# A change to a kernel

A Trainium2 kernel in raw Bass. Each change is traced through the code before it is run; then its result is given, and at the end why.

## The inputs

From the reference program:

~~~python
D_MODEL = 2048
BATCH = 1
SEQ = 256
DEPTH = 2
EXPAND = 2
D_INNER = EXPAND * D_MODEL
PLE_DIM = 256
N_MIXERS = 2
POOL_WINDOWS = (2, 4, 8, 16)
N_POOL_GROUPS = len(POOL_WINDOWS)
POOL_GROUP_DIM = D_INNER // N_POOL_GROUPS
LRU_HEADS = 16
LRU_BLOCK = D_INNER // LRU_HEADS
CONV_WIDTH = 4
LRU_C = 8.0
RMS_EPS = 1e-6
N_POOL_LAYERS = (DEPTH + 1) // 2
N_LRU_LAYERS = DEPTH // 2
MLA_HEADS = 8
MLA_NOPE = 128
MLA_ROPE = 64
MLA_QK = MLA_NOPE + MLA_ROPE
MLA_V = 128
MLA_Q_RANK = 512
MLA_KV_RANK = 512
MLA_WIDTH = MLA_HEADS * MLA_V
ROPE_THETA = 10000.0
Q_BLOCK = 128
SGU_GROUPS = 8
SGU_CHUNK = 128
SGU_WIDTH = 1024
SGU_GROUP_DIM = SGU_WIDTH // SGU_GROUPS
GLA_HEADS = 4
GLA_DK = 128
GLA_DV = 256
GLA_GATE_RANK = 16
GLA_TAU = 16.0
GLA_CHUNK = 128
GLA_WIDTH = GLA_HEADS * GLA_DV
N_BRANCH = 3
BRANCH_WIDTH = 1024
EPS = 1e-6
IN_COLS = sum(IN_SIZES)
IN_SPLITS = tuple(int(c) for c in np.cumsum(IN_SIZES)[:-1])
_drawn_inputs = setup_inputs
def setup_inputs(seed=0):
    out = dict(first_inputs(seed))
    for name, value in second_inputs(seed + 1).items():
        if name != "x":
            out[name + "_2"] = value
    return out
def setup_inputs(seed=0):
    import zlib
    import numpy as np
    out = dict(_drawn_inputs(seed))
    spreads = {}
    factors = {'conv_b': 3.203,
     'lru_ba': 8.0,
     'lru_bx': 8.0,
     'g_ple_in': 3.72,
     'norm_g_2': 8.0,
     'mla_cq_norm_2': 8.0,
     'mla_ckv_norm_2': 8.0,
     'mla_w_uq_2': 3.654,
     'mla_q_norm_2': 8.0,
     'mla_k_norm_2': 8.0,
     'sgu_v_norm_2': 8.0,
     'sgu_b_s_2': 8.0,
     'gla_w_a2_2': 5.455,
     'gla_b_a_2': 8.0,
     'gla_o_norm_2': 8.0}
    for name, (base, spread) in spreads.items():
        noise = np.random.default_rng([zlib.crc32(name.encode()), seed]).standard_normal(out[name].shape)
        drawn = base * np.exp(spread * noise) if base else spread * noise
        out[name] = __import__('jax').numpy.asarray(drawn.astype(out[name].dtype))
    for name, factor in factors.items():
        out[name] = (out[name] * factor).astype(out[name].dtype)
    return out
~~~

## The kernel

This version passes the check below. Parts that the changes do not touch are left out, as marked.

~~~python
from contextlib import ExitStack
import numpy as np
import concourse.bass as bass
from concourse import mybir
P = 128
HALF = P // 2
T = 256
D = 2048
DI = 4096
ND = D // P
NI = DI // P
PLE = 256
NP_ = PLE // P
UNIT_TILES = 8
UNIT = UNIT_TILES * P
SLOTS = 4
LOOKAHEAD = SLOTS - 1
BANKS = 4
# ... lines 19 to 39 left out
TAPS = 4
HEADS = 16
A_HEADS, NOPE, ROPE, RANK = 8, 128, 64, 512
# ... lines 43 to 53 left out
class Product:
    def __init__(self, depth, operand):
        self.depth, self.operand = depth, operand
class Stage:
    def __init__(self, name, products, turns, readers):
        self.name, self.products, self.turns, self.readers = name, products, turns, readers
# ... lines 60 to 66 left out
        self.width = len(products)
        ends = {p.first_tile + p.depth for p in products}
        ends |= {(u + 1) * UNIT_TILES for u in range(self.units)}
        self.marks = sorted(ends)
        self.n_banks = BANKS
# ... lines 72 to 77 stand in the diff
        if self.fed:
            return NEXT_BANKS[((i - 2) * self.width + j) % ALL_BANKS]
        if self.name == "plain":
            return PLAIN_BANKS[j % ALL_BANKS]
        if self.name == "wo":
            return WO_BANKS[i * self.width + j]
        return (self.bank0 + i * self.width + j) % self.n_banks
    def last_unit(self, i, j):
        whole = self.by_token or self.by_rows and i == 0
# ... lines 87 to 92 stand in the diff
    def link(self, eng, ins):
        ins.then_inc(self.sem, 1)
        self.steps += 1
        eng.wait_ge(self.sem, self.steps)
# ... lines 97 to 105 left out
def wait(eng, sem, value):
    if value > 0:
        eng.wait_ge(sem, value)
# ... lines 109 to 130 left out
def build(nc, weights, x_in, x_first_in, p_in, channels, inv_counts, tables, positions, w_a2, w_s, b_s, x_scratch,
          out):
    with ExitStack() as ctx:
        def sb(name, shape, dt=F32, into=ctx):
            return into.enter_context(nc.sbuf_tensor(name, shape, dt))
        def sem(name):
            return ctx.enter_context(nc.semaphore(name))
        raw = sb("raw", [P, SLOTS, UNIT])
        w_hi = sb("w_hi", [P, SLOTS, UNIT], F32R)
# ... lines 140 to 143 left out
        val = sb("val", [P, 4, T])
# ... lines 145 to 147 left out
        rstd_x = sb("rstd_x", [P, T])
# ... lines 149 to 168 left out
        def place(name, at, shape, dt=F32):
            with ExitStack() as over:
                if at:
                    sb(f"under_{name}", [P, int(at * 256)], F32, over)
                return sb(name, shape, dt, over)[:]
        inner, wide = place("inner", 0, [P, NI, 2 * T], F32R), place("wide", 64, [P, NI, T])
        o_buf, x_buf = wide[:, 0:ND, :], wide[:, ND:NI, :]
        gated = place("gated", 0, [P, ND, T])
# ... lines 177 to 182 stand in the diff
        gqk, g_v = place("gqk", 0, [P, 8, T]), place("g_v", 8, [P, 2, 1024])
        g_x, g_e = place("g_x", 16, [P, 4, T]), place("g_e", 20, [P, 4, T])
        g_d = [place("g_d0", 16, [P, 4, T]), place("g_d1", 20, [P, 4, T])]
        b_cum, g_q = place("b_cum", 24, [P, 4, T]), place("g_q", 28, [P, 4, T])
        wa2 = place("wa2", 56, [P, 512])
        g_o, g_a = place("g_o", 96, [P, 8, T]), place("g_a", 104, [P, 3, P])
        g_sq, g_rstd = place("g_sq", 105.5, [P, 2, T]), place("g_rstd", 107.5, [P, T])
# ... lines 190 to 213 left out
        banks = ctx.enter_context(nc.psum_tensor("banks", [P, BANKS, 2 * T], F32))
        ms_bank = ctx.enter_context(nc.psum_tensor("ms_bank", [P, 2 * T], F32))
        pm = ctx.enter_context(nc.psum_tensor("pm", [P, 3, 2 * T], F32))
        raw_in = [sem(f"raw_in{s}") for s in range(SLOTS)]
        hi_done, lo_done, pe_mark = sem("hi_done"), sem("lo_done"), sem("pe_mark")
        dve_read, act_read = sem("dve_read"), sem("act_read")
        act_ready, res_ready = sem("act_ready"), sem("res_ready")
        pool_done, tile_split = sem("pool_done"), sem("tile_split")
# ... lines 222 to 244 left out
            sem("gla_out"), sem("gla_sq"), sem("gla_normed"))
        att_qsq, att_rsq, att_qms, att_root, att_diag, att_spread, att_krstd, att_read, att_rep, att_roped = (
            sem("att_qsq"), sem("att_rsq"), sem("att_qms"), sem("att_root"), sem("att_diag"),
# ... lines 248 to 253 stand in the diff
        q_turned, q_cleared, q_moved, att_scores, att_max, att_exp, att_probs, att_turned, att_pt, att_o, att_done = (
            sem("q_turned"), sem("q_cleared"), sem("q_moved"), sem("att_scores"), sem("att_max"), sem("att_exp"),
            sem("att_probs"), sem("att_turned"), sem("att_pt"), sem("att_o"), sem("att_done"))
# ... lines 257 to 261 left out
        def col(name, m, n=1):
            c = COLUMN[name]
            return chan[:, c + m:c + m + n]
        from_xs = lambda turn, k: xs[:, k, :]
        from_inner = lambda turn, k: inner[:, k, :]
        stages = []
        def stage(name, products, turns, signals, count=None, readers=None):
            s = Stage(name, products, turns, readers or "D" * len(products))
            s.layer = layer
            s.counts = {}
            s.signals, s.count = signals, count or turns * len(products)
            s.n_banks = {"lru": LRU_BANKS, "squared": ALL_BANKS, "plain": ALL_BANKS}.get(name, BANKS)
            s.by_rows = s.fed or name == "wo" or name == "squared" and layer == 1
            stages.append(s)
        for layer in range(2):
            if layer == 0:
                stage("window", [Product(ND, from_xs) for _ in range(4)], NI // 4, "p")
                stage("pooled", [Product(8, lambda turn, k: inner[:, turn * 8 + k, :])
                                 for _ in range(8)], NI // 8, "")
                stage("silu", [Product(ND, from_xs) for _ in range(4)], NI // 4, "t q p")
            else:
                stage("conv", [Product(ND, from_xs) for _ in range(4)], NI // 4, "t q p")
                lru = []
                for h in range(4):
                    lru += [Product(2, lambda turn, k, h=h: inner[:, turn * 8 + 2 * h + k, :])
# ... lines 287 to 293 stand in the diff
            stages[-1].counts = {"t": ND, "q": ND, "p": ND - 2}
        for layer in (2, 3):
            by_token = lambda depth, x: [Product(4 * depth // 2, x) for _ in range(2)]
            four = lambda: [Product(ND, from_xs) for _ in range(4)]
            stage("gqk", four(), 2, "")
            stage("rope_k", [Product(ND, from_xs)], 1, "")
# ... lines 300 to 316 left out
        COUNTED = {"t": act_ready, "q": res_ready, "p": pool_done}
        unit0 = bank0 = mark0 = 0
        read0 = {"D": 0, "A": 0}
        base = dict.fromkeys(COUNTED, 0)
        for s in stages:
            bank0 = 0 if s.name in ("lru", "squared", "plain") else bank0
            s.unit0, s.bank0, s.base = unit0, bank0, dict(base)
            s.mark0, s.read0 = mark0, dict(read0)
            unit0 += s.turns * s.units
# ... lines 326 to 332 stand in the diff
        n_units = unit0
        assert n_units == weights.shape[0], (n_units, weights.shape)
        norms = {}
        for l in range(2):
            for which in ("enter", "out", "ple", "gate"):
# ... lines 338 to 356 left out
        def product_end(s, i, j):
            p = s.products[j]
            if s.by_token:
                return i * len(s.marks) + (s.mark0 + len(s.marks))
            if s.fed and i < 2:
                return s.mark0 + 2 * len(s.marks)
            if s.by_rows and i == 0:
                return s.mark0 + len(s.marks)
            return i * len(s.marks) + (s.mark0 + s.marks_to(p.first_tile + p.depth))
        def q_scale_of(tb, h):
            at = h // 4 * 8 + tb * 4 + h % 4
# ... lines 368 to 375 stand in the diff
            b, half = s.bank(i, j), slice(T, 2 * T) if s.fed and i == 1 else slice(0, T)
# ... lines 377 to 382 stand in the diff
                j -= 1
                if j < 0:
                    i, j = i - 1, s.width - 1
# ... lines 386 to 426 left out
        def _(sp):
            def load(n, slot):
                if n >= n_units:
                    return
                wait(sp, lo_done, n - SLOTS + 1)
                sp.dma_start(raw[:, slot, :], weights[n]).then_inc(raw_in[slot], 16)
# ... lines 433 to 436 left out
            def store(i, j0, j1):
                s = stages[-1]
                sp.wait_ge(*read_of(s, i, j1 - 1))
                m = slice(i * 4 + j0, i * 4 + j1)
                sp.dma_start(out[:, m, :], x_buf[:, m, :]).then_inc(out_done, 16)
# ... lines 442 to 452 left out
            sp.wait_ge(out_done, 16 * (s.turns + 3))
        @block.tensor
        def _(pe):
            def products(s, i, ready, after, side):
                tile = 0
                for j, p in enumerate(s.products):
                    bank = product_bank(s, i, j)
                    held = occupant(s, i, j)
                    if held is not None:
                        pe.wait_ge(*read_of(*held))
                    k = 0
                    while k < p.depth:
                        u, c = divmod(p.first_tile + k, UNIT_TILES)
                        n = min(p.depth - k, UNIT_TILES - c)
                        slot = (s.unit0 + u) % SLOTS
                        unit = i * s.units + (s.unit0 + u + 1)
                        if c == 0:
                            pe.wait_ge(hi_done, unit)
                        for t in range(n):
                            if ready is not None:
# ... lines 473 to 478 stand in the diff
                            pe.wait_ge(root_ready, norms[s.layer, SETTLED[s.layer, s.name, i, u]] + 1)
                            settle(slot, n - 1, p.operand(i, k)[:, 0:P])
                        if c == 0:
                            if side is not None:
                                side.run(at_unit(s, i, u) - 1)
                            pe.wait_ge(lo_done, unit)
# ... lines 485 to 491 stand in the diff
                        after[1]()
            def settle(slot, tile, moving):
                for _ in range(2):
                    nc.tensor.matmul(ms_bank[:, T:T + P], w_hi[:, slot, tile * P:(tile + 1) * P], moving,
                                     start=True, stop=True, skip_group_check=True)
            def four_runs(w):
                return w.rearrange("p (g c f) -> p c g f", c=4, f=4)
            def mix_sums_turned(c, cb):
                block_ = c * MIX_BLOCKS + cb
                pe.wait_ge(mix_added, 4 * block_ + 4)
                wait(pe, merged_ready, 2 * block_)
# ... lines 503 to 510 left out
            def token_products(s, i, side):
                for j in range(2):
                    held = occupant(s, i, j)
                    if held is not None:
                        pe.wait_ge(*read_of(*held))
                depth, per_unit = s.units * UNIT_TILES // 4, UNIT_TILES // 4
                for u in range(s.units):
                    slot, unit = (s.unit0 + i * s.units + u) % SLOTS, i * s.units + (s.unit0 + u + 1)
# ... lines 519 to 550 left out
            def first_unit(s, operand, ready, tile_of):
# ... lines 552 to 570 left out
                ins.then_inc(pe_mark, 1)
            def first_turn(s, operand, ready, after_unit):
                for j in range(4):
                    held = occupant(s, 0, j)
                    if held is not None:
                        pe.wait_ge(*read_of(*held))
                width = 8 if s.fed else 4
                for u in range(s.units * width // 4):
                    slot = (s.unit0 + u) % SLOTS
# ... lines 580 to 586 left out
                    if led:
                        pe.wait_ge(x_hi, 2 * s.layer * ND + 1)
                        for half in (slice(0, T), slice(T, 2 * T)):
                            for c, (k, j) in enumerate(tile_of):
                                bank, w = product_bank(s, j // 4, j % 4), slice(c * P, (c + 1) * P)
                                nc.tensor.matmul(bank, w_hi[:, slot, w], operand[:, k, half],
                                                 start=(j < 4 and half.start == 0), stop=False,
                                                 skip_group_check=True)
                            if half.start == 0:
                                ready(0)
                    for c, (k, j) in enumerate([] if led else tile_of):
# ... lines 598 to 603 stand in the diff
                                         skip_group_check=True)
                    settled = s.name == "window" and u == 2
                    if s.name == "window" and u == 15:
                        pe.wait_ge(root_ready, norms[0, "enter"] + 1)
                        settled = True
                    if s.name == "gate" and u == 0:
# ... lines 610 to 620 left out
                    for c, (k, j) in enumerate(tile_of):
                        bank, w = product_bank(s, j // 4, j % 4), slice(c * P, (c + 1) * P)
                        ins = nc.tensor.matmul(bank, w_lo[:, slot, w], operand[:, k, 0:T], start=False,
                                               stop=(k == s.products[0].depth - 1), skip_group_check=True)
                    ins.then_inc(pe_mark, 1)
# ... lines 626 to 635 left out
            def token_column(source):
                for tb in range(2):
                    ins = nc.tensor.matmul(ms_bank[:, T + tb:T + tb + 1], source[:, tb * P:(tb + 1) * P],
                                           tab[:, TABLE["ident"]][:, 0:1], start=(tb == 0), stop=(tb == 1),
                                           skip_group_check=True)
                ins.then_inc(tok_ready, 1)
            def latent_norms(c):
                yield 16
                pe.wait_ge(tok_read, 2 * c + 1)
                pe.wait_ge(pool_done, ends[c + 2, "latent"]["p"])
# ... lines 646 to 786 left out
            def attention_output(c, h):
# ... lines 788 to 792 left out
                nc.tensor.matmul(pm[:, 2, P:T], v1, probs_t[:, T:T + P], start=False, stop=True,
                                 skip_group_check=True).then_inc(att_o, 1)
# ... lines 795 to 822 left out
            feeds = 0
# ... lines 824 to 891 left out
        def _(sc):
# ... lines 893 to 994 left out
            def root(l, which, width=D, eps=eps_col):
# ... lines 996 to 998 left out
                nc.scalar.activation(rms[:], ms_bank[:, 0:T], ACT.Sqrt, scale=D / width,
                                     bias=eps).then_inc(root_ready, 1)
# ... lines 1001 to 1064 left out
            def attention(c):
# ... lines 1066 to 1084 left out
                for r in range(2):
                    yield 75 + 2 * r
                    sc.wait_ge(att_spread, 2 * c + r + 1)
                    for b in range(2):
                        at = 4 * r + 2 * b
                        nc.scalar.activation(k_rstd[:, at:at + 2, :].rearrange("p a b -> p (a b)"),
                                             pm[:, b, :], ACT.Copy).then_inc(att_krstd, 1)
                for h in range(A_HEADS + 2):
                    g = c * A_HEADS + h
                    if h >= 2:
                        yield 80 + 3 * h
                        sc.wait_ge(att_o, g - 1)
                        nc.scalar.activation(q_buf[:, h - 2, :], pm[:, 2, 0:T], ACT.Copy).then_inc(att_done, 1)
                    yield 81 + 3 * h if h else 80
                    if 1 <= h <= A_HEADS:
                        sc.wait_ge(att_turned, g)
                        nc.scalar.activation(probs_t[:], pm[:, 1, 0:3 * P], ACT.Copy).then_inc(att_pt, 1)
                    if h < A_HEADS:
                        sc.wait_ge(att_max, g + 1)
                        for tb in range(2):
                            span = slice(0, P) if tb == 0 else slice(P, 3 * P)
                            nc.scalar.activation(probs[h % 2][:, span], att_s[h % 2][:, span], ACT.Exp,
                                                 scale=q_scale_of(tb, h),
                                                 bias=s_bias[:, h % 2, tb:tb + 1],
# ... lines 1109 to 1112 left out
            sc.dma_start(chan[:, 0:ND], channels[:, 0:ND]).then_inc(gain_in, 16)
            fetch_x(2)
            sc.wait_ge(mean_made, 1)
# ... lines 1116 to 1121 stand in the diff
                    if s.name != "gate" and 0 < feeds < 5:
                        gate_root(feeds // 2 - 1)
                        for m in (ND - 2, ND - 1):
                            scale_gated(feeds // 2 - 1, m)
                    fed_turn(s, feeds, f"g_pre{l}" if l < 2 and s.name != "gate" else f"g_ple_in{l}" if l < 2 else
                             f"norm_g{l - 2}")
                    feeds += 1
                if s.name == "conv":
                    sc.dma_start(x_scratch, x_buf).then_inc(x_saved, 16)
                if s.name == "pooled":
                    nc.scalar.activation(tiny[:, 1, :], col("lru_L", 0, NI), ACT.Abs).then_inc(decay_e, 1)
                    sc.wait_ge(decay_e, 1)
                    nc.scalar.activation(tiny[:, 0, :], tiny[:, 1, :], ACT.Exp, scale=-1.0).then_inc(decay_e, 1)
# ... lines 1135 to 1137 left out
                if s.name == "gqk":
                    sc.wait_ge(pe_mark, s.mark0)
# ... lines 1140 to 1143 left out
                def head(i, h):
                    m = i * 8 + 2 * h
                    t = i * 4 + h
                    for j in range(4):
                        sc.wait_ge(pe_mark, product_end(s, i, 6 * h + j))
                        if j == 0:
                            wait(sc, lru_y, t - 1)
                        nc.scalar.activation(lru_act[h % 2][:, j, :], product_bank(s, i, 6 * h + j), ACT.Tanh, scale=0.5,
                                             bias=half_b[:, j // 2, m + j % 2:m + j % 2 + 1])\
# ... lines 1153 to 1160 left out
                def head_root(i, h):
# ... lines 1162 to 1164 left out
                    nc.scalar.activation(m_, m_, ACT.Sqrt, scale=1.0 / 16).then_inc(lru_root, 1)
                def turn(i):
                    for u in range(s.units):
                        n_ = s.unit0 + u + LOOKAHEAD
# ... lines 1169 to 1174 stand in the diff
                                head(i, h)
                            elif q == 1:
                                if i or h:
                                    for j in range(2):
                                        tanh_z(*((i, h - 1) if h else (i - 1, 3)), j)
                            elif q == 2:
                                head_decay(i, h)
                            elif q == 3:
# ... lines 1183 to 1188 stand in the diff
                                sc.wait_ge(pe_mark, product_end(s, i_, j))
                                nc.scalar.activation(gated[:, m, :], product_bank(s, i_, j), ACT.Copy)\
                                    .then_inc(act_read, 1)
                                if j == 13:
                                    hi_tiles(feeds, f"g_ple_in{l}", 1)
                                    split_hi(n_, n_ % SLOTS, used_before(s, i, u))
                                continue
                            if s.name == "squared":
                                sc.wait_ge(pe_mark, product_end(s, i_, j))
                                wait(sc, pool_done, m + (s.base["p"] - 3))
                                nc.scalar.activation(o_buf[:, m, :], product_bank(s, i_, j), ACT.Copy,
                                                     scale=col(f"g_post{l}", m))
# ... lines 1201 to 1205 left out
                            if s.name == "latent":
                                sc.wait_ge(*read_of(s, i_, j))
                                nc.scalar.activation(latent[:, m, 0:T], val[:, j % 4, :], ACT.Copy,
                                                     scale=col(("cq_g%d" if m < 4 else "ckv_g%d")
                                                               % (l - 2), m % 4)).then_inc(act_ready, 1)
                            if s.name == "ub" and m:
                                gelu_tanh(m - 1)
                            if s.name == "mix_gate":
                                sc.wait_ge(pe_mark, product_end(s, i_, j))
                                if s.block == s.branch == j == 0:
                                    sc.wait_ge(tok_read, 2 * (l - 2) + 1)
                                    sc.wait_ge(pool_done, s.base["p"])
                                elif s.branch == 1:
                                    sc.wait_ge(*read_of(stages[n - 1], 0, j))
                                else:
                                    wait(sc, mix_added, 4 * mix_block(s) + (j + 1 if s.branch else j - 1))
                                nc.scalar.activation(gate_of(j), product_bank(s, i_, j), ACT.Tanh,
                                                     scale=tok_half[:, j:j + 1]).then_inc(act_read, 1)
# ... lines 1224 to 1227 left out
                            if s.name == "gate" and m == 4:
                                sc.wait_ge(scaled, l * ND + 1)
                                for a, source in ((0, x_buf), (1, o_buf)):
                                    nc.scalar.activation(lead[:, a, :], source[:, 0, :], ACT.Copy,
                                                         scale=col("norm_g0" if l else "g_pre1", 0)).then_inc(lead_ready, 1)
                            if s.name in ("silu", "za", "zc", "zb"):
                                sc.wait_ge(*read_of(s, i_, j))
                                wait(sc, pool_done, m + (s.base["p"] - 3))
                                nc.scalar.activation(act[:, j % 4, :], val[:, j % 4, :], ACT.Tanh,
                                                     scale=0.5).then_inc(act_ready, 1)
# ... lines 1238 to 1244 left out
                        if s.name == "squared" and i == 0 and u == 6:
                            sc.wait_ge(res_ready, s.base["q"])
                            sc.dma_start(x_buf, x_scratch if l else x_in).then_inc(x_loaded, 16)
                            sc.dma_start(p_raw[:], p_in[l]).then_inc(p_loaded, 16)
                        if s.name == "squared" and i == 1 and u == 3:
                            sc.wait_ge(p_loaded, 16 * (l + 1))
                            sc.wait_ge(pe_mark, s.mark0)
                            nc.scalar.activation(xs[:, ND - NP_:ND, 0:T], p_raw[:], ACT.Copy).then_inc(p_hi, 1)
# ... lines 1253 to 1264 left out
                        if s.name == "wo" and l == 2 and i and u == 3:
                            for c in ((0, 1, 2), (3,), (4,))[i - 1]:
                                hi_tiles(5, "norm_g1", c)
                            if i < 3:
# ... lines 1269 to 1274 stand in the diff
                        m = block_ % MIX_BLOCKS * 4 + 2 * half
                        nc.scalar.activation(merged[:, m:m + 2, 0:T],
                                             turned_bank(half).rearrange("p (a b) -> p a b", a=2), ACT.Copy)\
                            .then_inc(merged_hi, 1)
                def tanh_z(i, h, j):
                    z = i * 8 + 2 * h + j
                    sc.wait_ge(*read_of(named[1, "lru"], i, 6 * h + 4 + j))
                    wait(sc, pool_done, z + (named[1, "lru"].base["p"] - 1))
                    nc.scalar.activation(act[:, j, :], act[:, 2 + j, :], ACT.Tanh, scale=0.5)\
                        .then_inc(act_ready, 1)
                def gate_tanh(m):
                    sc.wait_ge(*read_of(s, m // 4, m % 4))
                    nc.scalar.activation(act[:, m % 4, :], val[:, m % 4, :], ACT.Tanh,
                                         scale=0.5).then_inc(act_ready, 1)
                def last_tap(m):
                    sc.wait_ge(*read_of(s, m // 4, m % 4))
                    if m == ND:
                        sc.wait_ge(x_saved, 16)
                    nc.scalar.activation(wide[:, m, :], taps_in[:, m % 2, PAD:], ACT.Identity,
                                         scale=col(f"conv_w{TAPS - 1}", m), bias=col("conv_b", m))\
                        .then_inc(act_ready, 1)
                def gelu_tanh(m):
                    sc.wait_ge(inner_ready, gelus + m + 1)
                    a = act[:, m % 4, :] if s.name == "ub" else act[:, 2 * (m % 2):2 * (m % 2) + 2, :]
# ... lines 1299 to 1304 stand in the diff
                    gate_tanh(ND - 1)
                    nc.scalar.activation(power[:, 5:6], eps_col, ACT.Sqrt)
                if s.name == "ub":
                    gelu_tanh(7)
                if s.name in ("uq", "ub"):
                    gelus += 4 if s.name == "uq" else 8
# ... lines 1311 to 1314 left out
        def _(ve):
# ... lines 1316 to 1322 left out
            def product(s, i, j):
                ve.wait_ge(pe_mark, product_end(s, i, j))
                return product_bank(s, i, j)
# ... lines 1326 to 1330 left out
            def gate_norm(l):
                ve.wait_ge(root_ready, norms[l, "gate"] + 1)
# ... lines 1333 to 1566 left out
            def softmax_start(c, h):
                g, s_, slot = c * A_HEADS + h, att_s[h % 2], h % 2
# ... lines 1569 to 1586 left out
            def softmax_end(c, h):
                g, p_, slot = c * A_HEADS + h, probs[h % 2], h % 2
# ... lines 1589 to 1674 left out
            def window_split(m):
                a = act[:, m % 4, :]
                ve.wait_ge(pool_done, m + (stages[0].base["p"] + 1))
                link(nc.vector.scalar_tensor_tensor(out=a, in0=a, scalar=1.0 / POOL_WINDOWS[m // 8],
                                                    in1=win[:, m % 4, PAD:], op0=ALU.mult, op1=ALU.subtract))
# ... lines 1680 to 1686 stand in the diff
            for n, s in enumerate(stages):
                l = s.layer
                if n and s.name not in ("pooled", "lru", "squared", "uq", "uk", "uv", "mix_gate", "mix_branch", "wo"):
                    wait(ve, pool_done, s.base["p"])
                if s.fed:
                    if s.name != "gate" and 0 < feeds < 5:
# ... lines 1693 to 1699 left out
                def first(i, j):
                    m = i * s.width + j
                    if s.name == "conv" and m >= 2:
                        ve.wait_ge(res_ready, m + (s.base["q"] - 1))
                    v = val[:, j % 4, :]
                    if s.name == "plain":
                        if s.readers[j] == "D" and j < 11:
                            read_plain(j)
                    elif s.name == "window":
                        wait(ve, pool_done, m + (s.base["p"] - 3))
# ... lines 1710 to 1719 stand in the diff
                        nc.vector.tensor_tensor(v, product(s, i, j), rstd_x[:], ALU.mult)\
                            .then_inc(dve_read, 1)
                    elif s.name == "mix_gate":
                        return
                    elif s.name == "mix_branch":
                        ve.wait_ge(*read_of(stages[n - 1], 0, j))
                        if s.branch == 0:
                            wait(ve, mix_turned, mix_block(s))
                        nc.vector.scalar_tensor_tensor(
                            out=gate_of(j) if s.branch else sums_of(j), in0=gate_of(j), scalar=1.0,
                            in1=product(s, i, j), op0=ALU.add, op1=ALU.mult).then_inc(dve_read, 1)
                    elif s.by_token:
# ... lines 1732 to 1734 left out
                        if s.name == "vb" and m >= 2:
                            ve.wait_ge(res_ready, m + (s.base["q"] - 1))
# ... lines 1737 to 1744 left out
                        nc.vector.tensor_scalar(dest, product(s, i, j), tok_rstd[:, at + j:at + j + 1], None,
                                                ALU.mult).then_inc(dve_read, 1)
                    elif s.name in ("rope_k", "gqk", "uq", "uk"):
                        source = product(s, i, j)
                        dest = {"rope_k": ka, "gqk": gqk, "uq": q_buf, "uk": k_buf}[s.name]
                        dest = dest if s.name == "rope_k" else dest[:, m, :]
# ... lines 1751 to 1759 stand in the diff
                            .then_inc(dve_read, 1)
                def second(i, j):
                    m = i * s.width + j
                    v, a = val[:, j % 4, :], act[:, j % 4, :]
                    if s.name == "window":
                        window_split(m)
                    elif s.name == "mix_branch" and s.branch:
                        ve.wait_ge(*read_of(s, i, j))
                        nc.vector.tensor_tensor(sums_of(j), sums_of(j), gate_of(j), ALU.add).then_inc(mix_added, 1)
                    elif s.name == "conv":
                        x_, o_ = taps_in[:, j % 2, :], wide[:, m, :]
                        ve.wait_ge(act_ready, m + (s.base["t"] + 1))
# ... lines 1772 to 1779 left out
                    elif s.name == "latent":
                        ve.wait_ge(act_ready, m + (s.base["t"] + 1))
# ... lines 1782 to 1786 left out
                    elif s.name in ("silu", "za", "zc", "zb"):
                        y = {"silu": wide, "za": q_buf, "zc": g_o, "zb": s_mix}[s.name]
                        ve.wait_ge(act_ready, m + (s.base["t"] + 1))
# ... lines 1790 to 1797 left out
                    elif s.name == "gate":
                        ve.wait_ge(act_ready, m + (s.base["t"] + 1))
# ... lines 1800 to 1894 left out
                def turn(i):
                    for u in range(s.units):
# ... lines 1897 to 1960 left out
                        if s.name == "wo" and l == 2 and i and u == 4:
                            for c in ((0, 1, 2), (3,), (4,))[i - 1]:
                                lows(5, "norm_g1", c)
# ... lines 1964 to 1971 stand in the diff
                    gelus += s.count
                if s.name == "ub":
                    gelu(s, 6)
                    gelu(s, 7)
                    gelus += s.count
# ... lines 1977 to 1980 left out
        def _(gp):
            link = lambda ins: pool_chain.link(gp, ins)
            def split(dest, source):
                link(nc.gpsimd.tensor_copy(dest[:, 0:T], source))
                nc.gpsimd.tensor_tensor(dest[:, T:2 * T], source, dest[:, 0:T].bitcast(F32),
                                        ALU.subtract).then_inc(pool_done, 1)
            def gla(c):
                for n in range(2 * G_HEADS):
                    yield scored_at(n) - 4
                    if n == 0:
                        gp.wait_ge(*read_end(named[c + 2, "gv"]))
# ... lines 1992 to 1994 left out
                    gp.wait_ge(gla_decay, c * 2 * G_HEADS + n + 1)
                    h, half = divmod(n, 2)
                    for t in range(4):
                        m = 1 << (4 * half + t)
                        if t == 0:
                            gp.wait_ge(gla_q, c * 2 * G_HEADS + n + 1)
# ... lines 2001 to 2039 left out
            feeds = 0
            for n, s in enumerate(stages):
# ... lines 2042 to 2048 left out
                if s.name == "latent":
                    if l == 2:
                        gp.wait_ge(rope_done, 2)
                    link(nc.gpsimd.memset(acc_kv[:], 0.0))
                if s.name in ("squared", "gate", "latent"):
                    before_ = {"squared": "out", "gate": "gate", "latent": "cq"}
                    wait(gp, ms_ready, norms[l, before_[s.name]])
                    link(nc.gpsimd.memset(acc[:], 0.0))
                def post(i, j, group=None):
# ... lines 2058 to 2060 left out
                    wait(gp, pool_done, m + s.base["p"])
                    if s.name == "window":
                        x_ = win[:, j % 4, :]
                        gp.wait_ge(*read_of(s, i, j))
                        wait(gp, tile_split, m - 3)
# ... lines 2066 to 2073 left out
                        nc.gpsimd.tensor_tensor(start, start, inv_count[:, group, :], ALU.mult).then_inc(pool_done, 1)
                    elif s.name in ("silu", "za", "zc", "zb"):
                        gp.wait_ge(res_ready, m + (s.base["q"] + 1))
                        first_tile = {"za": 0, "zb": 8, "zc": 16}.get(s.name)
                        split(inner[:, m, :] if s.name == "silu" else y_abc[:, m + first_tile, :],
                              act[:, j % 4, :])
                    elif s.name == "latent":
                        gp.wait_ge(*read_of(s, i, j))
                        a, sum_ = val[:, j % 4, :], (acc if m < 4 else acc_kv)[:]
                        link(nc.gpsimd.tensor_tensor(sq[:], a, a, ALU.mult))
                        nc.gpsimd.tensor_tensor(sum_, sum_, sq[:], ALU.add).then_inc(pool_done, 1)
                        gp.wait_ge(pool_done, m + (s.base["p"] + 1))
                    elif s.name == "conv":
# ... lines 2087 to 2093 stand in the diff
                        gp.wait_ge(res_ready, m + (s.base["q"] + 1))
                        a = gated[:, m, :]
                        link(nc.gpsimd.tensor_tensor(sq[:], a, a, ALU.mult))
                        nc.gpsimd.tensor_tensor(acc[:], acc[:], sq[:], ALU.add).then_inc(pool_done, 1)
                        gp.wait_ge(pool_done, m + (s.base["p"] + 1))
                def turn(i):
                    if s.name == "lru":
                        for h in range(4):
                            t, m = i * 4 + h, i * 8 + 2 * h
                            gate_ = lru_act[h % 2][:, 2:4, :]
                            gp.wait_ge(lru_gated, t + 1)
                            b_ = lru_act[h % 2][:, 0:2, :]
                            gp.wait_ge(lru_root, t + 1)
# ... lines 2107 to 2120 left out
                def split_z(t):
                    for j in range(2):
                        z = 2 * t + j
                        wait(gp, pool_done, z + named[1, "lru"].base["p"])
                        gp.wait_ge(res_ready, z + (named[1, "lru"].base["q"] + 1))
                        split(inner[:, z, :], act[:, j, :])
                def gelu_inner(m):
# ... lines 2128 to 2130 left out
                    gp.wait_ge(*read_of(s, *divmod(m, s.width)))
                    wait(gp, res_ready, m + (s.base["q"] - (1 if s.by_token else 3)))
# ... lines 2133 to 2197 left out
def kernel(**inputs):
# ... lines 2199 to 2201 left out
    parts = []
# ... lines 2203 to 2222 left out
    part = {n: slice(starts[i], starts[i + 1]) for i, n in enumerate(names)}
# ... lines 2224 to 2237 left out
        parts += [tiles(w[:, part[n]]) for n in ("zc", "ub", "zb", "za")]
        gates = [by_token(g) for g in tiles(w[:, part["gate"]]).reshape(3, ND, ND, P, P)]
# ... lines 2240 to 2295 left out
~~~

## The check

Each version is built for the chip and then run in the instruction-level simulator with its race detector on. The run must end, and the outputs must be finite and agree with the reference within bounds. A version can fail by a data race, a semaphore race, a deadlock, NaN or inf, wrong values, a read of memory that it has not written, or a refusal by the build. The simulator fills memory that was never written with NaN and refuses most reads of bytes that still belong to an earlier tile. The race detector takes semaphore waits and drains, with what follows from them, as order. Queue order serves between TensorE's matmuls and transposes, except in the row-tile case below; on another engine it does not order a compute instruction's write after an earlier compute instruction's read, whatever the distance. It also counts as data races, when nothing orders them, two engines on one PSUM bank and 32-partition quadrant, reads included; two matmuls from different row tiles of one tiling mode into one bank and quadrant; and two Pool instructions in which different Q7 cores both read or both write the same 16 partitions, the cores being counted from each operand's start partition. A wait on an engine's compute instruction covers its earlier compute instructions. Most reads of SBUF or PSUM bytes last written under another tensor's name are refused, padding included.

## Change 1, to the kernel above

~~~diff
--- before.py
+++ after.py
@@ -72,6 +72,17 @@
         self.fed = name in FED
         self.by_rows = self.fed
         self.by_token = name in BY_TOKEN
+    def wide(self, i, j):
+        if self.name == "squared":
+            return i < 3
+        if self.name == "wo":
+            return (i, j) != (3, 3)
+        return self.name in ("pooled", "silu")
+    def readers_to(self, e, m):
+        if len(self.readers) > self.width:
+            return self.readers[:m].count(e)
+        turns, j = divmod(m, self.width)
+        return turns * self.readers.count(e) + self.readers[:j].count(e)
     def bank(self, i, j):
         if self.fed and i < 2:
             return WIDE_BANKS[j]
@@ -87,6 +98,8 @@
         return self.units - 1 if whole else self.products[j].last_unit
     def marks_to(self, tile):
         return sum(m <= tile for m in self.marks)
+def in_runs(a):
+    return a.rearrange("p (g c f) -> p c g f", c=4, f=4)
 class Chain:
     def __init__(self, sem):
         self.sem, self.steps = sem, 0
@@ -177,6 +190,8 @@
         win, inv_count = place("win", 96, [P, 6, PAD + T]), place("inv_count", 103, [P, 4, PAD])
         lru_act = [place("lru_act0", 96, [P, 4, T]), place("lru_act1", 100, [P, 4, T])]
         y_abc, merged = place("y_abc", 0, [P, 24, 2 * T], F32R), place("merged", 48, [P, ND, 2 * T], F32R)
+        low_part, whole = place("low_part", 104, [P, 2, T]), place("whole", 106, [P, 4, T])
+        pool_shift = place("pool_shift", 110, [P, NI])
         sq_sum = place("sq_sum", 40, [P, 4, T])
         latent = place("latent", 32, [P, 8, 2 * T], F32R)
         pos_int = place("pos_int", 96, [P, T], mybir.dt.int32)
@@ -248,6 +263,7 @@
             sem("att_spread"), sem("att_krstd"), sem("att_read"),
             sem("att_rep"), sem("att_roped"))
         lru_gated = sem("lru_gated")
+        low_read, squares_made, shift_made = sem("low_read"), sem("squares_made"), sem("shift_made")
         att_columns, att_rrows, att_scaled = sem("att_columns"), sem("att_rrows"), sem("att_scaled")
         row_spread, row_copied = sem("row_spread"), sem("row_copied")
         lead_ready, gla_folded, v_saved, v_mirrored = sem("lead_ready"), sem("gla_folded"), sem("v_saved"), sem("v_mirrored")
@@ -287,7 +303,7 @@
                             for _ in range(4)] + [Product(ND, from_xs) for _ in range(2)]
                 stage("lru", lru, HEADS // 4, "t q p", count=NI,
                       readers="AAAADD" * 4)
-            stage("squared", [Product(NI, from_inner) for _ in range(4)], ND // 4, "p", readers="AAAA")
+            stage("squared", [Product(NI, from_inner) for _ in range(4)], ND // 4, "p", readers="DDDD" * 3 + "AAAA")
             stage("plain", [Product(NP_, lambda turn, k: xs[:, ND - NP_ + k, :]) for _ in range(16)], 1, "",
                   readers="AAAD" * 4)
             stage("gate", [Product(ND, from_xs) for _ in range(4)], ND // 4, "t q p")
@@ -326,7 +342,7 @@
             bank0 += s.turns * s.width
             mark0 += s.turns * len(s.marks)
             for e in read0:
-                read0[e] += s.turns * s.readers.count(e)
+                read0[e] += s.readers_to(e, s.turns * s.width)
             for c in s.signals.split():
                 base[c] += s.counts.get(c, s.count)
             s.end = dict(base)
@@ -368,8 +384,9 @@
             return q_scale[:, at:at + 1]
         READ = {"D": dve_read, "A": act_read}
         def read_of(s, i, j):
-            e = s.readers[j]
-            return READ[e], i * s.readers.count(e) + (s.read0[e] + s.readers[:j + 1].count(e))
+            m = i * s.width + j
+            e = s.readers[m if len(s.readers) > s.width else j]
+            return READ[e], s.read0[e] + s.readers_to(e, m + 1)
         def read_end(s):
             return read_of(s, s.turns - 1, s.width - 1)
         def product_bank(s, i, j):
@@ -377,6 +394,9 @@
             if s.by_token:
                 half = slice(0, 2 * T)
             return banks[:, b, half] if b < BANKS else pm[:, b - BANKS, half]
+        def whole_bank(s, i, j):
+            b = s.bank(i, j)
+            return banks[:, b, :] if b < BANKS else pm[:, b - BANKS, :]
         def occupant(s, i, j):
             n, b = stages.index(s), s.bank(i, j)
             while True:
@@ -473,6 +493,10 @@
                                 ready(j, k + t)
                             w = slice((c + t) * P, (c + t + 1) * P)
                             x = p.operand(i, k + t)
+                            if s.wide(i, j):
+                                nc.tensor.matmul(in_runs(whole_bank(s, i, j)), w_hi[:, slot, w], in_runs(x),
+                                                 start=(k + t == 0), stop=False, skip_group_check=True)
+                                continue
                             nc.tensor.matmul(bank, w_hi[:, slot, w], x[:, 0:T], start=(k + t == 0), stop=False)
                             nc.tensor.matmul(bank, w_hi[:, slot, w], x[:, T:2 * T], start=False, stop=False)
                         if c == 0 and (s.layer, s.name, i, u) in SETTLED:
@@ -485,7 +509,8 @@
                         for t in range(n):
                             w = slice((c + t) * P, (c + t + 1) * P)
                             ins = nc.tensor.matmul(bank, w_lo[:, slot, w], p.operand(i, k + t)[:, 0:T],
-                                                   start=False, stop=(k + t == p.depth - 1))
+                                                   start=False, stop=(k + t == p.depth - 1),
+                                                   skip_group_check=s.wide(i, j))
                         ins.then_inc(pe_mark, 1)
                         k += n
                     if after is not None and j == after[0]:
@@ -598,6 +623,10 @@
                         if j == 0:
                             ready(k)
                         bank, w = product_bank(s, j // 4, j % 4), slice(c * P, (c + 1) * P)
+                        if s.wide(0, j):
+                            nc.tensor.matmul(in_runs(whole_bank(s, 0, j)), w_hi[:, slot, w], in_runs(operand[:, k, :]),
+                                             start=(k == 0), stop=False, skip_group_check=True)
+                            continue
                         nc.tensor.matmul(bank, w_hi[:, slot, w], operand[:, k, 0:T], start=(k == 0 and j < 4),
                                          stop=False, skip_group_check=True)
                         nc.tensor.matmul(bank, w_hi[:, slot, w], operand[:, k, T:2 * T], start=False, stop=False,
@@ -1116,6 +1145,7 @@
             nc.scalar.activation(power[:, 5:6], mean_d[:, 0:1], ACT.Copy)
             feeds = gelus = 0
             side = None
+            low_parts_read = []
             for n, s in enumerate(stages):
                 l = s.layer
                 if s.fed:
@@ -1169,6 +1199,8 @@
                         plain_end = s.name == "plain" and u == s.units - 1
                         if (i >= 2 or not s.fed) and not plain_end:
                             split_hi(i * s.units + n_, (i * s.units + n_) % SLOTS, used_before(s, i, u))
+                        while low_parts_read:
+                            finish_wide(*low_parts_read.pop(0))
                         if s.name == "lru":
                             h, q = divmod(u, 5)
                             if q == 0:
@@ -1183,6 +1215,11 @@
                                 head_root(i, h)
                         for i_, j in events(s, i, u):
                             m = i_ * s.width + j
+                            if s.name != "wo" and s.wide(i_, j):
+                                read_low_part(i_, j)
+                                if s.name != "pooled":
+                                    low_parts_read.append((i_, j))
+                                continue
                             if s.name == "plain":
                                 if s.readers[j] == "D":
                                     continue
@@ -1269,6 +1306,29 @@
                                 squares(5, i - 1)
                         if side is not None:
                             side.run(at_unit(s, i, u))
+                def read_low_part(i, j):
+                    m = i * s.width + j
+                    sc.wait_ge(pe_mark, product_end(s, i, j))
+                    if m >= 2:
+                        sc.wait_ge(*read_of(s, *divmod(m - 2, s.width)))
+                    part = whole_bank(s, i, j)[:, T:2 * T]
+                    if s.name == "pooled":
+                        sc.wait_ge(shift_made, 1)
+                        ins = nc.scalar.activation(low_part[:, m % 2, :], part, ACT.Identity,
+                                                   scale=col("pool_scale", m), bias=pool_shift[:, m:m + 1])
+                    else:
+                        ins = nc.scalar.activation(low_part[:, m % 2, :], part, ACT.Copy)
+                    ins.then_inc(low_read, 1)
+                def finish_wide(i, j):
+                    m = i * s.width + j
+                    sc.wait_ge(*read_of(s, i, j))
+                    wait(sc, pool_done, m + (s.base["p"] - 3))
+                    if s.name == "silu":
+                        nc.scalar.activation(act[:, j % 4, :], val[:, j % 4, :], ACT.Tanh, scale=0.5)\
+                            .then_inc(act_ready, 1)
+                    else:
+                        nc.scalar.activation(o_buf[:, m, :], whole[:, j, :], ACT.Copy, scale=col(f"g_post{l}", m))
+                        nc.scalar.activation(val[:, j, :], whole[:, j, :], ACT.Square).then_inc(squares_made, 1)
                 def high_of_sums(block_):
                     sc.wait_ge(mix_turned, block_ + 1)
                     for half in range(2):
@@ -1299,6 +1359,8 @@
                     nc.scalar.activation(a, a, ACT.Tanh, scale=GELU_A).then_inc(act_ready, 1)
                 for i in range(s.turns):
                     turn(i)
+                while low_parts_read:
+                    finish_wide(*low_parts_read.pop(0))
                 if s.name == "conv":
                     last_tap(NI - 1)
                 if s.name == "gate":
@@ -1680,7 +1742,7 @@
                 link(nc.vector.tensor_copy(inner[:, m, 0:T], a))
                 nc.vector.tensor_tensor(inner[:, m, T:2 * T], a, inner[:, m, 0:T].bitcast(F32),
                                         ALU.subtract).then_inc(tile_split, 1)
-            feeds = gelus = 0
+            feeds = gelus = low_base = 0
             side = None
             half_done = []
             decay_steps = lru_decay()
@@ -1710,10 +1772,23 @@
                         nc.vector.tensor_tensor(win[:, j % 4, PAD:], product(s, i, j), rstd_x[:],
                                                 ALU.mult).then_inc(dve_read, 1)
                     elif s.name == "pooled":
-                        nc.vector.tensor_scalar(wide[:, m, :], product(s, i, j), col("pool_b", m),
-                                                col("pool_scale", m), ALU.add, ALU.mult)\
+                        ve.wait_ge(low_read, low_base + m + 1)
+                        nc.vector.scalar_tensor_tensor(
+                            out=wide[:, m, :], in0=product(s, i, j), scalar=col("pool_scale", m),
+                            in1=low_part[:, m % 2, :], op0=ALU.mult, op1=ALU.add).then_inc(dve_read, 1)
+                    elif s.name == "silu":
+                        ve.wait_ge(low_read, low_base + m + 1)
+                        link(nc.vector.tensor_tensor(v, product(s, i, j), low_part[:, m % 2, :], ALU.add))
+                        nc.vector.tensor_tensor(v, v, rstd_x[:], ALU.mult).then_inc(dve_read, 1)
+                    elif s.name == "squared":
+                        if not s.wide(i, j):
+                            return
+                        ve.wait_ge(low_read, low_base + m + 1)
+                        if i:
+                            ve.wait_ge(squares_made, l * 12 + m - 3)
+                        nc.vector.tensor_tensor(whole[:, j, :], product(s, i, j), low_part[:, m % 2, :], ALU.add)\
                             .then_inc(dve_read, 1)
-                    elif s.name in ("silu", "gate", "za", "zc", "zb", "ub", "latent"):
+                    elif s.name in ("gate", "za", "zc", "zb", "ub", "latent"):
                         if s.name in ("latent", "ub"):
                             wait(ve, pool_done if s.name == "latent" else inner_ready,
                                  (s.base["p"] if s.name == "latent" else gelus) + m - 3)
@@ -1751,9 +1826,15 @@
                         r_ = {"uq": rstd_r, "uk": rstd_kv}.get(s.name, rstd_x)
                         nc.vector.tensor_tensor(dest, source, r_[:], ALU.mult).then_inc(dve_read, 1)
                     elif s.name == "wo":
-                        nc.vector.scalar_tensor_tensor(
-                            out=x_buf[:, m, :], in0=product(s, i, j), scalar=0.5, in1=x_buf[:, m, :],
-                            op0=ALU.mult, op1=ALU.add).then_inc(dve_read, 1)
+                        parts = [product(s, i, j)]
+                        if s.wide(i, j):
+                            parts.append(whole_bank(s, i, j)[:, T:2 * T])
+                        for part in parts:
+                            ins = nc.vector.scalar_tensor_tensor(
+                                out=x_buf[:, m, :], in0=part, scalar=0.5, in1=x_buf[:, m, :], op0=ALU.mult, op1=ALU.add)
+                            if part is not parts[-1]:
+                                link(ins)
+                        ins.then_inc(dve_read, 1)
                     elif s.name == "conv":
                         x_ = taps_in[:, j % 2, :]
                         nc.vector.tensor_tensor(x_[:, PAD:], product(s, i, j), rstd_x[:], ALU.mult)\
@@ -1964,8 +2045,13 @@
                         if side is not None:
                             side.run(at_unit(s, i, u))
                 window_rest, half_done = half_done, []
+                if s.name == "pooled":
+                    nc.vector.tensor_tensor(pool_shift, col("pool_b", 0, NI), col("pool_scale", 0, NI), ALU.mult)\
+                        .then_inc(shift_made, 1)
                 for i in range(s.turns):
                     turn(i)
+                if s.name in ("pooled", "silu", "squared"):
+                    low_base += sum(s.wide(*divmod(m, s.width)) for m in range(s.turns * s.width))
                 while half_done and s.name != "window":
                     second(*divmod(half_done.pop(0), s.width))
                 if s.name == "vb":
@@ -2087,7 +2173,10 @@
                         gp.wait_ge(res_ready, m + (s.base["q"] + 1))
                         split(inner[:, m, :], wide[:, m, :])
                     elif s.name == "squared":
-                        gp.wait_ge(*read_of(s, i, j))
+                        if s.wide(i, j):
+                            gp.wait_ge(squares_made, l * 12 + m + 1)
+                        else:
+                            gp.wait_ge(*read_of(s, i, j))
                         nc.gpsimd.tensor_tensor(acc[:], acc[:], val[:, j, :], ALU.add).then_inc(pool_done, 1)
                         gp.wait_ge(pool_done, m + (s.base["p"] + 1))
                     elif s.name == "gate":
~~~

### Trace

1. The hunks in order.
 - `Stage.wide` selects `squared` turns 0 to 2, all of `wo` but (3,3), `pooled` and `silu`. `readers_to` counts reads.
 - `in_runs` permutes a 512-column operand.
 - New buffers are `low_part` (104, 2 KiB), `whole` (106, 4 KiB) and `pool_shift` (110, 128 bytes).
 - New semaphores are `low_read`, `squares_made` and `shift_made`.
 - `squared` readers become `"DDDD" * 3 + "AAAA"`, and `read0` and `read_of` follow.
 - `whole_bank` gives all 512 columns.
 - TensorE's `products` and `first_turn` issue one 512-column matmul in place of two.
 - ScalarE gains `read_low_part`, `finish_wide` and the list `low_parts_read`.
 - VectorE gets new `pooled`, `silu`, `squared` and `wo` reads, `low_base` and `pool_shift`.
 - Pool waits on `squares_made` in `squared`.

2. Read counts. `squared` has width 4 and 16 readers. For (0,0), m=0, `readers_to("D",1)`=1. For (2,3), m=11, the D count is 12. For (3,3), m=15, the A count is 4. `read0` advances by 12 and 4, matching the VectorE and ScalarE increments. For `silu` (3,3), m=15, `divmod(16,4)` gives 4 turns and 16 reads. `lru` has 24 readers and width 24, and `plain` has 16 and 16, so both take the unchanged arithmetic. This closes.

3. The matmul. `in_runs` turns 512 columns into [P,4,32,4] on output and moving operand alike, so each column lands where it began. The output is 512 fp32, one 2 KiB bank. `start=(k + t == 0)` overwrites both halves. The `w_lo` matmul then accumulates into columns 0 to 255, whose written bits are set. The Trainium skill's page on PSUM says one matmul may fill at most a bank and that a first matmul clears the bits of the whole bank on the 32-partition quadrants it writes, here all four, so no second group may be open there when it starts.

4. Could another group live in the second half? `product_bank` uses `slice(T, 2 * T)` only for `s.fed and i == 1`. Is `silu` fed? `hi_tiles(5, "norm_g1", c)` and `gate_root(feeds // 2 - 1)` fix the feeds as window, gate, conv, gate, gqk, gqk. `silu` reuses the window's `xs`, so it is not among them. `occupant` works by bank, and TensorE waits on its `read_of` before the start. This closes.

5. Two readers of one bank. `read_low_part` reads columns 256 to 511 on ScalarE and then increments `low_read`. VectorE waits `ve.wait_ge(low_read, low_base + m + 1)` before reading columns 0 to 255. `dve_read` follows, and TensorE waits for that, so no two engines meet in the bank. `low_base` is 0 for `pooled`, 32 for `silu`, 64 for layer 0 `squared` and 76 for layer 1. ScalarE increments `low_read` in the same sequence.

6. Values. `pooled`: ScalarE makes scale*low + b*scale, with `pool_shift` guarded by `shift_made`, and VectorE adds scale*high. The sum equals the old (x+b)*scale. `silu` adds the halves, is linked, then multiplies by `rstd_x`. `wo` adds 0.5 times each half, with `link(ins)` between. Each VectorE instruction has at most one PSUM input. These close.

7. `squared` buffers. `finish_wide` waits on the VectorE read and on `pool_done` for `val`. Its Square increments `squares_made`, which covers the preceding Copy. VectorE rewrites `whole[:, j, :]` for m=4 after `squares_made` reaches l*12+1, which is m=0 finished. Pool at m=11 waits for l*12+12. In the by-rows first turn of layer 1 four products end together. VectorE's turn 0 needs no `squares_made`, and ScalarE's `low_part` reuse waits only on VectorE, so no cycle forms. This closes.

8. `low_part` has two slots. Within a stage the guard is `if m >= 2: sc.wait_ge(*read_of(s, *divmod(m - 2, s.width)))`. What guards m=0 and m=1 at a stage's start? From `silu` to `squared`, the flush `while low_parts_read: finish_wide(...)` waits for the read of m=31, so that boundary closes. From `pooled` to `silu` there is no flush, because `if s.name != "pooled": low_parts_read.append(...)` leaves `pooled` out.

9. Following that boundary. `pooled` m=30 uses slot 0, and VectorE reads it in its `scalar_tensor_tensor`. `silu` m=0 writes slot 0 from ScalarE. ScalarE's last `pooled` waits were for reads of m=28 (at m=30) and m=29 (at m=31). At `silu` m=0 the only wait in `read_low_part` is `pe_mark` for product (0,0).

10. Does `pe_mark` carry the read of m=30? `silu` starts at bank 0 (32+32 products, modulo 4). Its (0,0) product evicts `pooled` m=28, so TensorE waits for that read only. Bank 2, holding m=30, is taken by `silu` (0,2). Product 0 fills units 0 and 1, and product 2 begins in unit 4, after the mark. The occupant path does not order it.

11. Does weight splitting carry it? TensorE also waits `lo_done` for `silu` units 0 and 1. The low splitter's lines are left out. If VectorE splits three units ahead and before the trip's product reads, as ScalarE does with `split_hi`, then `silu` unit 1 is split in `pooled`'s last turn at u=6, just before m=30 is read. If reads precede the split, or the lookahead is shorter, the read is ordered. The raw-load path is weaker: the load for `silu` unit 4 waits only for `silu` unit 0's low split.

12. `silu` m=1 over `pooled` m=31 is safe. With two units per product, `finish_wide(0, 0)` runs before the m=1 read and waits on a later `dve_read`. So the opening is exactly one write, `silu` m=0 into `low_part[:, 0, :]`.

13. Space and names. `whole` ends at 110 KiB and `pool_shift` at 110.125. The visible neighbour `g_rstd` ends at 108.5, so growth is small, and the total cannot be formed. `low_part`, `whole` and `pool_shift` are each written under their own names before their first reads. Any other buffers over 104 to 110 in layers 0 and 1 would be in lines left out.

14. Deadlock. VectorE's second half of `silu` m waits for `act_ready`, given by `finish_wide` one trip later. That trip's `split_hi` depends on a raw load needing a low split already made and on TensorE having finished an earlier unit. None of these waits depends back on that second half.

15. Weighing. Arithmetic, counts and banks close. The fault with the best support is a write-after-read race on `low_part` slot 0 between `pooled` m=30 on VectorE and `silu` m=0 on ScalarE, since no printed wait orders them. Only the order of the unseen low split could. The forecast is a data race, with real room for a pass.

Verdict before the run: it fails with a data race (chance of passing: 42 in 100).

### Result

The version failed with a data race.

~~~text
RaceCondition: Single-core race (core 0)
WRITE(low_part) without proper synchronization with prior op READ(low_part) which is DVE instruction #300, but this WRITE is only synchronized with DVE instructions through #299.
Prior Instruction I-33546 : DVE TensorScalarPtr wait:S[pe_mark]>=95 out=[dt.float32@wide_set+7680:[[8192, 128], [1, 256]]] in=[dt.float32@banks_set+1024:[[2048, 128], [1, 256]], dt.float32@chan_set+190:[[664, 128], [1, 1]], dt.float32@low_part_set:[[512, 128], [1, 256]]] op0=AluOpType.mult reverse0=False op1=AluOpType.add reverse1=False apply_transpose=False is_tensor_scalar_addr=False is_scalar_tensor_tensor=True is_tensor_tensor_scan=False negate_second_output=False  update:S[dve_read]++1
Current Instruction I-27893 : ACT Activation wait:S[pe_mark]>=98 out=[dt.float32@low_part_set:[[512, 128], [1, 256]]] in=[dt.float32@banks_set+256:[[2048, 128], [1, 256]], 0, 1, 0] func=ActivationFunctionType.Copy  update:S[low_read]++1
~~~

## Trying a fix

Step 9 of the trace found this fault. DVE instruction #300 reads `low_part` slot 0 for `pooled` m=30 (`wide_set+7680` is 30 * 256); the ACT Copy for `silu` m=0 is ordered only through #299. The new guard must reach back across the stage boundary.

~~~diff
--- before.py
+++ after.py
@@ -1312,4 +1312,6 @@
                     if m >= 2:
                         sc.wait_ge(*read_of(s, *divmod(m - 2, s.width)))
+                    elif s.name == "silu":
+                        sc.wait_ge(*read_of(stages[n - 1], 3, 6 + m))
                     part = whole_bank(s, i, j)[:, T:2 * T]
                     if s.name == "pooled":
~~~

For `silu` m=0 and m=1 the wait names the VectorE reads of `pooled` (3,6) and (3,7), m=30 and m=31, the last users of the two slots. Their `low_read` increments come earlier on ScalarE, so the wait should not close a cycle. Later boundaries are flushed by `finish_wide`. The remaining risk is a second fault that this race hid: a neighbour of `low_part` or `whole` in left-out lines, or a deadlock from the deferred reads. Chance of passing: 77 in 100.

The patched version passed the check.

The pass confirms that a cross-stage wait closes the race and that no further fault hid behind it in the simulator; the patched version was not run on a chip. The patch cures the fault and keeps the whole change. It gives up only the overlap of `silu` m=0's ScalarE read with VectorE's read of `pooled` m=30. The m=1 wait adds no order, since `finish_wide(0, 0)` already waits for a later `dve_read`.

## Why change 1 failed

The deciding rule comes from the check and the message: a write on one engine must be ordered after another engine's earlier read of the same bytes, by semaphore waits or drains and what follows from them. Before the change there was no `low_part`: VectorE alone read each `pooled` and `silu` product from its bank, and TensorE's occupant wait guarded that bank. The Trainium skill's overview says engines run independently and unsynchronised access to the same memory is a real hazard. A chip could therefore overwrite slot 0 before VectorE reads it (not run).

The trace in hindsight. Steps 8 to 10 decided it, and they hold. Step 11 rested on the left-out low split. The result settles it: that split does not order the read.

Step 4 inferred `FED` from partial lines, and step 13 could not see every neighbour of the new buffers. The patched version's pass supports steps 3 to 7, 13 and 14, for the simulator only. It also fits step 12, but does not test it alone, because the patch adds a wait at `silu` m=1 too.

To carry over. When a double buffer is shared by consecutive stages, check the first writes of each stage against the last reads of the stage before. A guard indexed from a counter that restarts per stage leaves those writes unordered unless a flush or another wait covers them.
